# A change to a kernel

A Trainium2 kernel in Tile. Each change is traced through the code before it is run; then its result is given, and at the end why.

## The inputs

From the reference program:

~~~python
D_MODEL = 1024
BATCH = 1
SEQ = 512
DEPTH = 1
DEC_BATCH = 8
DEC_SEQ = 4
PAST_LEN = 1024
PAGE_SIZE = 128
HEAD_DIM = 64
NSA_HEADS = 8
NSA_KV_HEADS = 2
NSA_GROUP = NSA_HEADS // NSA_KV_HEADS
CMP_LEN = 32
CMP_STRIDE = 16
CMP_RATIO = CMP_LEN // CMP_STRIDE
CMP_HIDDEN = 64
SLC_BLOCK = 64
SLC_RATIO = SLC_BLOCK // CMP_STRIDE
N_SELECT = 16
WINDOW = 512
Q_BLOCK = 128
N_KV_SLOTS = 6
GLA_HEADS = 4
GLA_DK = 64
GLA_DV = 128
GLA_LOWRANK = 16
GLA_NORMALIZER = 16.0
GLA_CHUNK = 32
N_BUCKETS = 32
MAX_DISTANCE = 128
D_FF = ((8 * D_MODEL + 767) // 768) * 256
D_PLE = 256
EPS = 1e-6
NEG_INF = -1e30
FORCED_SCORE = 1e9
NSA_Q_DIM = NSA_HEADS * HEAD_DIM
NSA_KV_DIM = N_KV_SLOTS * NSA_KV_HEADS * HEAD_DIM
NSA_GATE_DIM = 3 * NSA_HEADS
GLA_QK_DIM = GLA_HEADS * GLA_DK
GLA_V_DIM = GLA_HEADS * GLA_DV
MIX_WIDTH = NSA_Q_DIM + GLA_V_DIM
IN_SPLITS = (NSA_Q_DIM, NSA_KV_DIM, NSA_GATE_DIM, GLA_QK_DIM, GLA_QK_DIM, GLA_V_DIM, GLA_LOWRANK, GLA_V_DIM)
IN_DIM = sum(IN_SPLITS)
~~~

The reference program's inputs, by name, type and shape:

~~~text
x_prompt: float32 [1, 512, 1024]
x_sample: float32 [8, 4, 1024]
cache_nsa_kv: float32 [1, 80, 128, 4, 2, 64]
cache_win_kv: float32 [1, 8, 512, 2, 2, 64]
state_gla: float32 [1, 8, 4, 64, 128]
page_table: int32 [8, 8]
p_prompt: float32 [1, 1, 512, 256]
p_sample: float32 [1, 8, 4, 256]
norm_mix: float32 [1, 1024]
w_in: float32 [1, 1024, 2856]
cmp_pe: float32 [1, 2, 32, 64]
cmp_w1: float32 [1, 2, 2048, 64]
cmp_w2: float32 [1, 2, 64, 64]
w_gk: float32 [1, 16, 256]
b_gk: float32 [1, 256]
gla_norm: float32 [1, 128]
w_o: float32 [1, 1024, 1024]
norm_ffn: float32 [1, 1024]
w_gate: float32 [1, 1024, 2816]
w_up: float32 [1, 1024, 2816]
w_down: float32 [1, 2816, 1024]
w_ple: float32 [1, 256, 1024]
norm_ple: float32 [1, 1024]
w_ple_gate: float32 [1, 1024, 1024]
rel_bias: float32 [32, 8]
norm_final: float32 [1024]
~~~

## The kernel

This version passes the check below. Parts that the changes do not touch are left out, as marked.

~~~python
from contextlib import ExitStack, nullcontext
import numpy as np
import concourse.bass as bass
import concourse.tile as tile
from concourse import mybir
from concourse._compat import with_exitstack
F32 = mybir.dt.float32
F32R = mybir.dt.float32r
I32 = mybir.dt.int32
AF = mybir.ActivationFunctionType
ALU = mybir.AluOpType
AX = mybir.AxisListType
D = 1024
SEQ = 512
NB = 8
NT = 4
NS = NB * NT
TT = SEQ + NS
PT, SC, NP = 2, 2, 6
HALF = ((0, 256), (256, TT))
KT = D // 128
NFF = 22
EPS = 1e-6
BIG = 1e30
FM_GLA = ("qg0", "qg1", "kg0", "kg1", "gg0", "gg1", "gg2", "gg3", "gl")
FM_NSA = ("kc", "vc", "ks", "kw", "q0", "q1", "q2", "q3")
FM = FM_GLA + FM_NSA
@with_exitstack
def kernel_body(ctx: ExitStack, tc: tile.TileContext, i: dict, o: dict):
    nc = tc.nc
    PE, ACT, DVE, POOL, SP = nc.tensor, nc.scalar, nc.vector, nc.gpsimd, nc.sync
    PSUM = bass.MemoryType.PSUM
    def pool(name, bufs=1, space=None, stack=ctx, side=None):
        kw = {"reuse_waits": "tile"}
        if space is not None:
            kw["space"] = space
        if side is not None:
            kw["side"] = side
        return stack.enter_context(tc.tile_pool(name=name, bufs=bufs, **kw))
    cst = pool("cst")
# ... lines 41 to 43 left out
    pe, sp = [None], [None]
    def mm(out, lhsT, rhs, start=True, stop=True):
        pe[0] = PE.matmul(out, lhsT, rhs, start=start, stop=stop)
    def proj_ps(name="pj"):
        return psp.tile([128, 512], F32, name=name, tag="pj")
    def load_x(t, hf):
        c0, c1 = HALF[hf]
        for k in range(0, KT, 4):
            SP.dma_start(t[:, k:k + 4, c0:c1], i["xT"][:, k:k + 4, c0:c1])
    def const(name, shape, dtype=F32, src=None):
        t = cst.tile(list(shape), dtype, name="c_" + name)
        SP.dma_start(t, i[name] if src is None else src)
        return t
    ones = cst.tile([128, 128], F32, name="ones")
    DVE.memset(ones, 1.0)
    mhalf = cst.tile([128, 4], F32, name="mhalf")
    DVE.memset(mhalf, -0.5)
    gcols = cst.tile([128, 4, KT], F32, name="gcols")
    pt = cst.tile([1, 64], I32, name="pt")
    ptb = cst.tile([128, 64], I32, name="ptb")
    pidx = cst.tile([128, 64], I32, name="pidx")
    issued = []
    def gather_page(dst, n, src):
        POOL.indirect_dma_start(out=dst, out_offset=None, in_=src.rearrange("a p c -> (a p) c"),
                                in_offset=bass.IndirectOffsetOnAxis(ap=pidx[:, n:n + 1], axis=0))
    def load_page(dst, n, src):
        def go():
            v = SP.value_load(pt[0:1, n:n + 1], min_val=0, max_val=src.shape[0] - 1)
            return SP.dma_start(dst, src[bass.ds(v, 1)].rearrange("a p c -> p (a c)"))
        if len(issued) < 4:
            issued.append(go())
        else:
            with tc.issue_after(issued[-4].ins):
                issued.append(go())
    third, count = [], [0, 0, 0]
    def fetch(src, n):
        own, b = (third[0], 1) if third and count[1] % 3 == 0 else (wp, 2)
        raw = own.tile([128, 1024], F32, name="wraw", bufs=b)
        count[1] += 1
        sp[0] = SP.dma_start(raw[:, :n], src)
        return raw
    def load_w(src, n, lo=None, dst=None, raw=None):
        raw = fetch(src, n) if raw is None else raw
        if dst is None:
            count[0] += 1
            own, b = (third[0], 1) if third and count[0] % 3 == 0 else (wp, 2)
            dst = [own.tile([128, 1024], F32R, name=name, bufs=b) for name in ("wh", "wl")]
        wh, wl = dst
        if lo is POOL:
            POOL.tensor_scalar(wh[:, :n], raw[:, :n], 1.0, 0.0, op0=ALU.mult, op1=ALU.add)
        else:
            ACT.copy(wh[:, :n], raw[:, :n])
        if lo is POOL:
            POOL.tensor_tensor(wl[:, :n], raw[:, :n], wh[:, :n], op=ALU.subtract)
        else:
            DVE.tensor_sub(wl[:, :n], raw[:, :n], wh[:, :n])
        return wh, wl
    def acc3(ps, n, w, wk, xh, xl, xk, hf, start, stop):
        c0, c1 = HALF[hf]
        wh, wl = w
        s = slice(wk * 128, (wk + 1) * 128)
        mm(ps[:, :n], wh[:, s], xh[:, xk, c0:c1], start=start, stop=False)
        mm(ps[:, :n], wh[:, s], xl[:, xk, c0:c1], start=False, stop=False)
        mm(ps[:, :n], wl[:, s], xh[:, xk, c0:c1], start=False, stop=stop)
    def proj(nk, xh, xl, hf, w):
        c0, c1 = HALF[hf]
        ps = proj_ps()
        for k in range(nk):
            acc3(ps, c1 - c0, w, k, xh, xl, k, hf, k == 0, k == nk - 1)
        return ps
    def sq_add(scr, acc, x, first):
        n = x.shape[-1]
        if first:
            ACT.activation(acc[:, :n], x, AF.Square)
        else:
            s = scr.tile([128, 288], F32, name="sq", bufs=2)
            ACT.activation(s[:, :n], x, AF.Square)
            DVE.tensor_add(acc[:, :n], acc[:, :n], s[:, :n])
    def rstd(scr, psn, accs, hf):
# ... lines 123 to 127 left out
        a = scr.tile([128, 4], F32, name="pst", bufs=2)
        r = scr.tile([128, 4], F32, name="prs", bufs=2)
        dg = scr.tile([128, 288], F32, name="ndg", bufs=2)
        for b, m, e in ((0, 128, 2), (2, 32, 3))[:hf + 1]:
            DVE.tensor_scalar(a[0:m, b:e], st[0:m, 2 * b:2 * e:2], 1.0 / D, EPS, op0=ALU.mult, op1=ALU.add)
            POOL.tensor_tensor(r[0:m, b:e], a[0:m, b:e], mhalf[0:m, b:e], op=ALU.pow)
            for z in range(b, e):
                DVE.tensor_scalar_mul(dg[0:m, 128 * z:128 * z + m], ident[0:m, 0:m], r[0:m, z:z + 1])
        return dg
    def bcast(psn, dg, hf):
        bc = psn("bc")
        mm(bc[:, 0:256], ones, dg[:, 0:256])
        if hf:
            mm(bc[:, 256:288], ones[0:32, :], dg[0:32, 256:288])
        return bc
    def norm_split(scr, h, bc, hf, g, xh, xl):
        c0, c1 = HALF[hf]
        n = c1 - c0
        r = scr.tile([128, 288], F32, name="nrs", bufs=2)
        ACT.copy(r[:, :n], bc[:, :n])
        for k in range(KT):
            t = scr.tile([128, 288], F32, name="xn", bufs=3)
            gk = gcols[:, g, k:k + 1]
            last = (POOL if k % 2 else DVE).tensor_tensor(t[:, :n], h[:, k, c0:c1], r[:, :n], op=ALU.mult)
            ACT.activation(xh[:, k, c0:c1], t[:, :n], AF.Copy, scale=gk)
            DVE.scalar_tensor_tensor(xl[:, k, c0:c1], t[:, :n], gk, xh[:, k, c0:c1], op0=ALU.mult, op1=ALU.subtract)
        return last, r
    nsa = ctx.enter_context(ExitStack())
    op_ = pool("op", stack=nsa)
    qF = op_.tile([128, NB, 32], F32, name="qF")
    POOL.memset(qF, 0.0)
    KTl = op_.tile([128, NB, 72], F32, name="KTl")
    VT = op_.tile([72, NB, 128], F32, name="VT")
    VCH = op_.tile([32, 2, 2, 64], F32R, name="VCH")
    GT = op_.tile([128, 4, 24], F32, name="GT")
    gate = [op_.tile([128, 4], F32, name=f"gate{z}") for z in range(2)]
    glr = op_.tile([64, TT], F32, name="glr")
    vnew = drp.tile([NS, 256], F32, name="vnew")
    biasd = drp.tile([128, 712], F32, name="biasd")
    lsd = drp.tile([128, 5, 256], F32, name="lsd")
    att_ = ctx.enter_context(ExitStack())
    ak = pool("ak", stack=att_)
    KD = [[ak.tile([128, 1056], F32R, name=f"KD{z}{g}") for g in range(2)] for z in range(2)]
    VHL = ak.tile([128, 4, 4, 2, 64], F32R, name="VHL")
    bia = ak.tile([128, 2496], F32, name="bia")
    band = bia[:, 0:2048].rearrange("p (h c) -> p h c", h=8)
    cb = bia[:, 2048:2496].rearrange("p (h c) -> p h c", h=8)
    rowv = ak.tile([128, 1], F32, name="rowv")
    psa = pool("psa", space=PSUM, stack=att_)
    def g1(name="g1"):
        return psa.tile([128, 512], F32, name=name, tag="sc", bufs=SC)
    xpool = ctx.enter_context(ExitStack())
    xp = pool("xp", stack=xpool, side="right")
    inp = ctx.enter_context(ExitStack())
    xh = xp.tile([128, KT, TT], F32R, name="xh")
    xl = xp.tile([128, KT, TT], F32R, name="xl")
    gx = pool("gx", stack=inp, side="right")
    xt = gx.tile([128, KT * TT], F32, name="x", tag="x")
    x = xt.rearrange("p (k t) -> p k t", k=KT)
    cpool = ctx.enter_context(ExitStack())
    cp = pool("cp", stack=cpool, side="right")
    first = ctx.enter_context(ExitStack())
    tp_ = pool("tp", stack=first)
    early = ctx.enter_context(ExitStack())
    np_ = pool("np", stack=early)
    SP.dma_start(gcols, i["gcols"])
    r_kc = fetch(i["win_fm"][FM.index("kc")], 1024)
    load_x(x, 0)
    load_x(x, 1)
    ident = const("ident", (128, 128))
    r_vc = fetch(i["win_fm"][FM.index("vc")], 1024)
    w_kc = load_w(None, 1024, raw=r_kc)
    xu = [np_.tile([128, KT, TT], F32R, name="xu" + z) for z in "hl"]
    for hf in range(2):
        c0, c1 = HALF[hf]
        for k in range(KT):
            gk, v = gcols[:, 0, k:k + 1], x[:, k, c0:c1]
            ACT.activation(xu[0][:, k, c0:c1], v, AF.Copy, scale=gk)
            DVE.scalar_tensor_tensor(xu[1][:, k, c0:c1], v, gk, xu[0][:, k, c0:c1], op0=ALU.mult, op1=ALU.subtract)
    w_vc = load_w(None, 1024, raw=r_vc)
    rb = []
    def input_norm(hf):
        c0, c1 = HALF[hf]
        n = c1 - c0
        sq = [np_.tile([128, 288], F32, name="sq", bufs=5) for _ in range(KT)]
        for k in range(KT):
            if k % 2:
                ACT.activation(sq[k][:, :n], x[:, k, c0:c1], AF.Square)
                DVE.tensor_add(sq[k][:, :n], sq[k - 1][:, :n], sq[k][:, :n])
            else:
                POOL.tensor_tensor(sq[k][:, :n], x[:, k, c0:c1], x[:, k, c0:c1], op=ALU.mult)
            if k % 4 == 3:
                DVE.tensor_add(sq[k][:, :n], sq[k - 2][:, :n], sq[k][:, :n])
        dg = rstd(np_, g1, sq[3::4], hf)
        return norm_split(np_, x, bcast(g1, dg, hf), hf, 0, xh, xl)
    def scaled(t, hf):
        c0, c1 = HALF[hf]
        DVE.tensor_mul(t[:, c0:c1], t[:, c0:c1], rb[hf][:, :c1 - c0])
    w1 = cp.tile([128, 2, 8, 128], F32, name="w1")
    SP.dma_start(w1, i["w1"])
    w2 = cp.tile([128, 64], F32, name="w2")
    SP.dma_start(w2, i["w2"])
    cpv = cp.tile([128, 2, 8, 66], F32, name="cpv")
    SP.dma_start(cpv[:, :, :, 64:66], i["pe"])
    hA = cp.tile([128, NB * 128 + 64], F32, name="hA")
    peb = cp.tile([128, 1], F32, name="peb")
    def page_block(b):
        pg = xc[:, 2048 * (b % 2):2048 * (b % 2) + 2048].rearrange("p (j c) -> p j c", j=8)
        with tc.issue_after(last.ins):
            for j in range(8):
                if j % 2:
                    load_page(pg[:, j, :], b * 8 + j, i["pgc"])
                else:
                    gather_page(pg[:, j, :], b * 8 + j, i["pgc"])
        return pg
    pages = []
    def block(b):
        pg = pages[b]
        for s in range(2):
            ps = g1("cps")
            with tc.issue_after(pe[0].ins):
                for k in range(8):
                    c = s * 128 + k * 16
                    mm(ps[:, :128], w1[:, s, k, :], pg[:, :, c:c + 16], start=k == 0, stop=k == 7)
            tmp = cp.tile([64, 2, 64], F32, name="ctmp", bufs=2)
            r0 = s * 64
            dst = hA[r0:r0 + 64, b * 128:b * 128 + 128].rearrange("p (g n) -> p g n", g=2)
            pv = ps[:, :128].rearrange("p (j g n) -> p g j n", j=8, g=2)
            ACT.copy(tmp.rearrange("p g (j n) -> p g j n", n=8), pv[64:128])
            ACT.copy(dst.rearrange("p g (j n) -> p g j n", n=8), pv[0:64])
            DVE.tensor_add(dst[:, :, 0:63], dst[:, :, 0:63], tmp[:, :, 1:64])
        if b + 2 < NB:
            pages.append(page_block(b + 2))
    def gelu2(ct, y, h):
        DVE.tensor_scalar_add(h, h, peb[:, 0:1])
        ACT.activation(ct, h, AF.Square)
        DVE.tensor_scalar(ct, ct, 0.044715, 1.0, op0=ALU.mult, op1=ALU.add)
        DVE.tensor_mul(ct, ct, h)
        ACT.activation(ct, ct, AF.Tanh, scale=float(np.sqrt(2.0 / np.pi)))
        DVE.scalar_tensor_tensor(y, ct, 1.0, h, op0=ALU.add, op1=ALU.mult)
    def compress_prompt():
        h = hA[:, 1024:1088]
        for s in range(2):
# ... lines 271 to 274 left out
            tmp = cp.tile([64, 66], F32, name="ptmp", bufs=2)
# ... lines 276 to 281 left out
        ct = cp.tile([128, 64], F32, name="ctp")
        y = cp.tile([128, 64], F32, name="yp")
# ... lines 284 to 298 left out
    def compress_pages():
        cty = gx.tile([128, KT * TT], F32, name="cty", tag="x")
# ... lines 301 to 312 left out
    DVE.memset(glr, 1.0)
    def fm_tile(name, evac, w=None, lo=None, then=None, xs=None):
        w = w or load_w(i["win_fm"][FM.index(name)], 1024, lo)
        for hf in range(2):
            c0, c1 = HALF[hf]
            evac(proj(KT, *(xs or (xh, xl)), hf, w), hf, c0, c1, c1 - c0)
            if then:
                then(hf)
    def tm_group(gi, evac, lo=None, then=None):
        w = [load_w(i["win_tm"][gi, kk], 1024, lo) for kk in range(2)]
        for t in range(5):
            c0 = 128 * t if t < 4 else TT - 128
            ps = proj_ps()
            for k in range(KT):
                wh, wl = w[k // 4]
                s = slice((k % 4) * 256, (k % 4) * 256 + 256)
                x0, x1 = xh[:, k, c0:c0 + 128], xl[:, k, c0:c0 + 128]
                mm(ps[:, :256], x0, wh[:, s], start=k == 0, stop=False)
                mm(ps[:, :256], x0, wl[:, s], start=False, stop=False)
                mm(ps[:, :256], x1, wh[:, s], start=False, stop=k == KT - 1)
            evac(ps, t)
            if then:
                then(t)
    def ev_c(s):
        raw = cp.tile([128, TT], F32, name="kraw", bufs=2)
        def then():
            for hf in range(2):
                scaled(raw, hf)
            ACT.dma_start(o["kv_fm"][s], raw)
            rv = raw[:, :SEQ].rearrange("p (n s t) -> p s n t", s=8, t=2)
            for g in range(2):
                for s2 in range(2):
                    DVE.tensor_copy(cpv[64 * s2:64 * s2 + 64, s, :, 32 * g:32 * g + 32],
                                    rv[64 * g:64 * g + 64, :, :, s2])
        def f(ps, hf, c0, c1, n):
            ACT.copy(raw[:, c0:c1], ps[:, :n])
        return f, then
    def ev_k(br, scale=None):
        raw = cp.tile([128, TT], F32, name="kraw", bufs=2)
        def f(ps, hf, c0, c1, n):
            ACT.copy(raw[:, c0:c1], ps[:, :n])
            src_, z0 = ps, 0
            if scale:
                scaled(raw, hf)
                src_, z0 = raw, c0
            a = 32 + 512 * br + 256 * hf
            for g in range(2):
                src = src_[64 * g:64 * g + 64, z0:z0 + 256]
                for q in range(2):
                    hv, lv = (KD[z][g][64 * q:64 * q + 64, a:a + 256] for z in range(2))
                    ACT.copy(hv, src)
                    DVE.tensor_sub(lv, src, hv)
            if hf:
                DVE.tensor_copy(KTl[:, :, 64 + 4 * br:68 + 4 * br],
                                src_[:, z0 + 256:z0 + 288].rearrange("p (b t) -> p b t", t=4))
                ACT.dma_start(o["kv_fm"][2 + br], raw)
        return f
    def ev_q(r):
        def f(ps, hf, c0, c1, n):
            for g in range(2):
                src = ps[64 * g:64 * g + 64, :256]
                hi = Q[g][64 * g:64 * g + 64, r, 256 * hf:256 * hf + 256]
                lo = Q[g][64 - 64 * g:128 - 64 * g, r, 256 * hf:256 * hf + 256]
                ACT.activation(hi, src, AF.Copy, scale=-0.125)
                DVE.scalar_tensor_tensor(lo, src, -0.125, hi, op0=ALU.mult, op1=ALU.subtract)
                if hf:
                    ACT.activation(qF[64 * g:64 * g + 64, :, 16 * g + 4 * r:16 * g + 4 * r + 4],
                                   ps[64 * g:64 * g + 64, 256:288].rearrange("p (b t) -> p b t", t=4),
                                   AF.Copy, scale=-0.125)
        return f
    def ev_v(ps, t):
        raw = cp.tile([128, 256], F32, name="vraw", bufs=2)
        if t < 4:
            ACT.copy(raw, ps[:, :256])
            ACT.dma_start(o["kv_tm"][128 * t:128 * t + 128], raw)
            pv = ps[:, :256].rearrange("p (a d) -> p a d", a=4)
            ACT.copy(VHL[:, t, :, 0, :], pv)
            DVE.tensor_sub(VHL[:, t, :, 1, :], pv, VHL[:, t, :, 0, :])
        else:
            ACT.copy(raw[0:32], ps[96:128, :256])
            ACT.dma_start(o["kv_tm"][SEQ:], raw[0:32])
            ACT.dma_start(vnew, raw[0:32])
            vv = vnew.rearrange("(b t) d -> t b d", t=4)
            for br in range(2):
                SP.dma_start(VT[64 + 4 * br:68 + 4 * br], vv[:, :, 128 * br:128 * br + 128])
    def ev_gl(ps, hf, c0, c1, n):
        ACT.copy(glr[32:48, c0:c1], ps[32:48, :n])
        ACT.activation(glr[0:24, c0:c1], ps[0:24, :n], AF.Tanh, scale=0.5)
    def gates():
        sel = cp.tile([24, 12], F32, name="sel")
        SP.dma_start(sel, i["sel"])
        ps = g1("gps")
        for q in range(4):
            PE.transpose(ps[:, 24 * q:24 * q + 24], glr[0:24, 128 * q:128 * q + 128], ident[0:24, 0:24])
        DVE.tensor_scalar(GT.rearrange("p a b -> p (a b)"), ps[:, 0:96], 0.5, 0.5, op0=ALU.mult, op1=ALU.add)
        sgS = cp.tile([24, NS], F32, name="sgS")
        DVE.tensor_scalar(sgS, glr[0:24, SEQ:], 0.5, 0.5, op0=ALU.mult, op1=ALU.add)
        for bg in range(2):
            gs = cp.tile([24, 4, 8, 4], F32, name="gs", bufs=2)
            DVE.tensor_mul(gs, sgS[:, 16 * bg:16 * bg + 16].rearrange("p (b t) -> p b t", t=4)[:, :, None, :].to_broadcast([24, 4, 8, 4]),
                           sel[:, 0:8][:, None, :, None].to_broadcast([24, 4, 8, 4]))
            ps = g1("gsp")
            mm(ps[:, 0:4], gs.rearrange("p b h t -> p (b h t)"), sel[:, 8:12])
            DVE.tensor_copy(gate[bg], ps[:, 0:4])
    def decays(dp):
        wgk = dp.tile([64, 256], F32, name="wgk")
        SP.dma_start(wgk[32:49, :], i["wgk"])
        ls = dp.tile([128, 5, 256], F32, name="ls")
        zm = dp.tile([128, 5, 256], F32, name="zm")
# ... lines 422 to 424 left out
            n = 128 if t < 4 else 32
            ps = g1("zps")
            mm(ps[:n, :256], glr[32:49, 128 * t:128 * t + n], wgk[32:49, :])
            ACT.activation(ls[:n, t, :], ps[:n, :256], AF.Abs)
            ACT.activation(ls[:n, t, :], ls[:n, t, :], AF.Exp, scale=-1.0)
            DVE.tensor_scalar(zm[:n, t, :], ps[:n, :256], 0.0, None, op0=ALU.min)
        ACT.activation(ls, ls, AF.Ln, bias=1.0)
        DVE.tensor_sub(ls, zm, ls)
        ACT.dma_start(lsd, ls)
    evs = [ev_c(z) for z in range(2)]
    fm_tile("kc", evs[0][0], w_kc, xs=xu)
    _, r = input_norm(0)
    rb.append(r)
    fm_tile("vc", evs[1][0], w_vc, xs=xu)
    last, r = input_norm(1)
    rb.append(r)
    for ev in evs:
        ev[1]()
    SP.dma_start(ptb, i["pt"].to_broadcast([128, 64]))
    SP.dma_start(pt, i["pt"])
    piota = const("piota", (128, 1))
    DVE.tensor_scalar(pidx, ptb, 128.0, piota[:, 0:1], op0=ALU.mult, op1=ALU.add)
    rel = tp_.tile([128, 8], F32, name="rel")
    r31 = tp_.tile([128, 8], F32, name="r31")
    for t in range(4):
        SP.dma_start(rel[32 * t:32 * t + 32], i["rel"])
    SP.dma_start(r31, i["rel"][31:32, :].to_broadcast([128, 8]))
    relm = tp_.tile([128, 2], F32, name="relm")
    SP.dma_start(relm, i["relm"])
    DVE.tensor_sub(rel, r31, rel)
    DVE.tensor_scalar(rel, rel, relm[:, 0:1], relm[:, 1:2], op0=ALU.mult, op1=ALU.add)
    dlt = tp_.tile([128, 4], F32, name="dlt")
    SP.dma_start(dlt, i["dlt"])
    ohp = tp_.tile([32, 1440], F32, name="ohp")
    SP.dma_start(ohp, i["ohp"])
    tab = tp_.tile([8, 1440], F32, name="tab")
    for z in range(3):
        ps = g1("tps")
        mm(ps[0:8, 0:480], rel[0:32, :], ohp[:, 480 * z:480 * z + 480])
        DVE.tensor_copy(tab[:, 480 * z:480 * z + 480], ps[0:8, 0:480])
    tabd = drp.tile([8, 1440], F32, name="tabd")
    SP.dma_start(tabd, tab)
    fm_tile("ks", ev_k(0, True), xs=xu)
    xc = gx.tile([128, KT * TT], F32, name="xc", tag="x")
    pages += [page_block(b) for b in range(2)]
    early.close()
    tp_ = pool("tq", stack=first)
    flip = tp_.tile([128, 128], F32, name="flip")
    SP.dma_start(flip, i["flip"])
    SP.dma_start(rowv, i["rowv"])
    rv = tp_.tile([128, 2496], F32, name="rv")
    SP.dma_start(rv[:, 0:2048].rearrange("p (h c) -> p h c", h=8),
                 bass.AP(tensor=tabd.tensor, offset=tabd.offset, ap=[[1, 128], [1440, 8], [1, 256]]))
    for pa in range(8):
        SP.dma_start(rv[16 * pa:16 * pa + 16, 2048:].rearrange("p (h c) -> p h c", h=8),
                     bass.AP(tensor=tabd.tensor, offset=tabd.offset + 384 + pa, ap=[[66, 16], [1440, 8], [1, 56]]))
    for z in range(5):
        ps = g1("fps")
        c0, c1 = 512 * z, min(512 * z + 512, 2496)
        mm(ps[:, :c1 - c0], flip, rv[:, c0:c1])
        ACT.copy(bia[:, c0:c1], ps[:, :c1 - c0])
    ohs = tp_.tile([128, 712], F32, name="ohs")
    SP.dma_start(ohs, i["ohs"])
    relS = tp_.tile([128, 4, 32], F32, name="relS")
    DVE.tensor_mul(relS[:, 0, :].rearrange("p (h t) -> p h t", t=4), rel[:, :, None].to_broadcast([128, 8, 4]),
                   dlt[:, None, :].to_broadcast([128, 8, 4]))
    DVE.tensor_copy(relS[:, 1:4, :], relS[:, 0:1, :].to_broadcast([128, 3, 32]))
    biasT = tp_.tile([128, 712], F32, name="biasT")
    for a, b in ((0, 512), (512, 712)):
        ps = g1("bps")
        mm(ps[:, 0:b - a], relS.rearrange("p a b -> p (a b)"), ohs[:, a:b])
        ACT.copy(biasT[:, a:b], ps[:, 0:b - a])
    SP.dma_start(biasd, biasT)
    block(0)
    compress_prompt()
    first.close()
    aq = pool("aq", stack=att_)
    Q = [aq.tile([128, 4, SEQ], F32R, name=f"Q{g}") for g in range(2)]
    fm_tile("kw", ev_k(1))
    block(1)
    block(2)
    fm_tile("gl", ev_gl)
    with ExitStack() as dcy:
        decays(pool("dp", stack=dcy))
    tm_group(0, ev_v, then=lambda t: block({1: 3, 3: 4}[t]) if t in (1, 3) else None)
    for r in range(3):
        fm_tile(f"q{r}", ev_q(r))
        block(5 + r)
    fm_tile("q3", ev_q(3))
    gates()
    compress_pages()
    cpool.close()
    gv = pool("gv", stack=inp, side="right")
    vg = gv.tile([128, 5, 512], F32, name="vg")
    gin = gx.tile([128, KT * TT], F32, name="gin", tag="x")
    qg = gin[:, 0:2 * TT].rearrange("p (a t) -> p a t", a=2)
    kg = gin[:, 2 * TT:4 * TT].rearrange("p (a t) -> p a t", a=2)
    om_n = gin[:, 4 * TT:].rearrange("p (a t) -> p a t", a=4)
    sq_ = pool("sq", stack=inp, side="right")
    pp_ = pool("pp", stack=att_, side="right")
    def ev_scaled(dst, idx, scale):
        def f(ps, hf, c0, c1, n):
            ACT.activation(dst[:, idx, c0:c1], ps[:, :n], AF.Copy, scale=scale)
        return f
    def ev_vg(gi):
        def f(ps, t):
            cs = slice((gi - 1) * 256, gi * 256)
            if t < 4:
                ACT.copy(vg[:, t, cs], ps[:, :256])
            else:
                ACT.copy(vg[0:32, 4, cs], ps[96:128, :256])
        return f
    def ttr(out, in0, in1, init, acc):
        DVE.tensor_tensor_reduce(out=out, in0=in0, in1=in1, scale=1.0, scalar=init, op0=ALU.add, op1=ALU.min, accum_out=acc)
    def unit(qb, g):
        n1 = 128 * (qb + 1)
        nn = min(256, n1)
        nf = n1 - nn
        mn = pp_.tile([128, 4, 8], F32, name="mnp", bufs=2)
        sm = pp_.tile([128, 4, 3, 2], F32, name="smp", bufs=2)
        sc = pp_.tile([128, 4, 3], F32, name="scp", bufs=2)
        POOL.memset(sm, 0.0)
        Ps = []
        def qk(ps, r, a, n):
            for z in range(2):
                mm(ps, Q[g][:, r, 128 * qb:128 * qb + 128], KD[z][g][:, a:a + n], start=z == 0, stop=z == 1)
        for r in range(4):
            P = pp_.tile([128, 544], F32, name="Pp", bufs=NP)
            P1 = P[:, 32 + n1:32 + 2 * n1] if qb < 2 else pp_.tile([128, 512], F32, name="Pq", bufs=5)[:, 0:n1]
            Ps.append((P, (P[:, 32:32 + n1], P1)))
        def first(r, C):
            ttr(Ps[r][0][:, 0:32], C, cb[:, 4 * g + r, 24 - 8 * qb:56 - 8 * qb], 3e38, mn[:, r, 0:1])
        if qb == 3:
            Z = g1("sc")
            for r in range(4):
                qk(Z[:, 32 * r:32 * r + 32], r, 0, 32)
            for r in range(4):
                first(r, Z[:, 32 * r:32 * r + 32])
        for r in range(4):
            hd = 4 * g + r
            P, Pv = Ps[r]
            X = g1("sc")
            if qb == 0:
                qk(X[:, 0:32], r, 0, 32)
                for z in range(2):
                    mm(X[:, 32:288], Q[g][:, r, 0:128], KD[z][g][:, 32:].rearrange("p (b c) -> p b c", b=2)[:, :, 0:128],
                       start=z == 0, stop=z == 1)
                first(r, X[:, 0:32])
                S2 = X[:, 32:160], X[:, 160:288]
            else:
                Y = g1("sc")
# ... lines 576 to 578 left out
                else:
                    qk(X[:, :32 + n1], r, 0, 32 + n1)
                    first(r, X[:, 0:32])
                    S2 = X[:, 32:32 + n1], Y[:, :n1]
                qk(Y[:, :n1], r, 544, n1)
# ... lines 584 to 589 left out
            for b in range(2):
# ... lines 591 to 593 left out
                ACT.activation(Pv[b][:, nf:], Pv[b][:, nf:], AF.Exp, bias=m[:, 1 + b:2 + b], scale=-1.0,
                               accum_out=sm[:, r, 1 + b, 1:2])
        DVE.tensor_reduce(sc, sm, axis=AX.X, op=ALU.add)
        DVE.reciprocal(sc, sc)
        DVE.tensor_mul(sc, sc, GT[:, qb, :].rearrange("p (b h r) -> p h r b", b=3, h=2)[:, g])
        if qb == 0:
            DVE.tensor_scalar_mul(sc[:, :, 0], sc[:, :, 0], rowv[:, 0:1])
        for r in range(4):
            P = Ps[r][0]
# ... lines 603 to 607 left out
        O = psa.tile([128, 512], F32, name="pO", tag="pO", bufs=1)
        blocks = [(None, None)] + [(kt, b) for b in range(2) for kt in range(qb + 1)]
        for z, (kt, b) in enumerate(blocks):
            tp = psa.tile([128, 512], F32, name="pT", tag="pT", bufs=PT)
            w = 32 if kt is None else 128
            for r in range(4):
                P, Pv = Ps[r]
                PE.transpose(tp[0:w, 128 * r:128 * r + 128],
                             P[:, 0:32] if kt is None else Pv[b][:, 128 * kt:128 * kt + 128], ident)
            ph = pp_.tile([128, 512], F32R, name="ph", bufs=3)
            pl = pp_.tile([128, 512], F32R, name="pl", bufs=3)
            ACT.copy(ph[0:w], tp[0:w])
            DVE.tensor_sub(pl[0:w], tp[0:w], ph[0:w])
            if kt is None:
                vst = VCH[:, g, :, :].rearrange("p a d -> p (a d)")
            else:
                vst = VHL[:, kt, 2 * b + g, :, :].rearrange("p a d -> p (a d)")
            mm(O, vst, ph[0:w], start=z == 0, stop=False)
            mm(O, vst, pl[0:w], start=False, stop=z == len(blocks) - 1)
            if z % 4 == 2:
                tick()
        tmp = pp_.tile([128, 512], F32, name="pOt", bufs=1)
# ... lines 630 to 633 left out
    biasS = pp_.tile([128, 712], F32, name="biasS")
    SP.dma_start(biasS, biasd)
    Gm = pp_.tile([128, 128], F32, name="Gm")
    SP.dma_start(Gm, i["Gm"])
    kc = pp_.tile([128, 14], F32, name="kc")
    SP.dma_start(kc, i["kc"])
    SG = []
    def ss(name):
        return psa.tile([128, 512], F32, name=name, tag="ss", bufs=1)
    def s_head(bg):
        P = sq_.tile([128, 1608], F32, name="Ps", bufs=2)
        mn = sq_.tile([128, 8], F32, name="mns", bufs=2)
        sm = sq_.tile([128, 16], F32, name="sms", bufs=2)
        ps = ss("stail")
        for b4 in range(4):
            mm(ps[32 * b4:32 * b4 + 32, 0:72], qF[:, 4 * bg + b4, :], KTl[:, 4 * bg + b4, :])
        DVE.tensor_tensor_reduce(out=P[:, 1536:1600], in0=ps[:, 0:64], in1=biasS[:, 640:704], scale=1.0, scalar=3e38,
                                 op0=ALU.add, op1=ALU.min, accum_out=mn[:, 0:1])
        DVE.tensor_add(P[:, 1600:1608], ps[:, 64:72], biasS[:, 704:712])
        DVE.tensor_reduce(mn[:, 1:3], P[:, 1600:1608].rearrange("p (b t) -> p b t", b=2), axis=AX.X, op=ALU.min)
# ... lines 654 to 657 left out
        ps = ss("simp")
        mm(ps[:, 0:64], Gm, pc)
        imp = pp_.tile([128, 64], F32, name="imp", bufs=2)
        ACT.copy(imp, ps[:, 0:64])
        im = imp.rearrange("p (k n) -> p k n", n=4)
        sl = sq_.tile([128, 4, 16], F32, name="sl", bufs=2)
        DVE.tensor_reduce(sl[:, 0, :], im[:, :, 0:3], axis=AX.X, op=ALU.add)
        DVE.scalar_tensor_tensor(sl[:, 1, 1:15], sl[:, 0, 1:15], 2.0, im[:, 1:15, 3], op0=ALU.mult, op1=ALU.add)
        DVE.tensor_add(sl[:, 1, 1:15], sl[:, 1, 1:15], im[:, 0:14, 3])
        DVE.tensor_reduce(mn[:, 5:6], sl[:, 1, 1:15], axis=AX.X, op=ALU.min)
# ... lines 668 to 673 left out
    def s_chunk(bg, c):
        P, pc, pen, mn, sm = SG[bg]
        ps = ss("sS")
        for b4 in range(4):
            b = 4 * bg + b4
            kt = pp_.tile([128, 512], F32, name="kch", bufs=2)
# ... lines 680 to 688 left out
        if c == 0:
            DVE.tensor_tensor_reduce(out=P[:, 0:512].rearrange("p (k c) -> p k c", c=64),
                                     in0=ps.rearrange("p (k c) -> p k c", c=64),
                                     in1=pen[:, 0:8, None].to_broadcast([128, 8, 64]), scale=1.0,
                                     scalar=mn[:, 1:2], op0=ALU.add, op1=ALU.min, accum_out=mn[:, 3:4])
        elif c == 1:
            DVE.tensor_add(P[:, 896:1024], ps[:, 384:512], biasS[:, 0:128])
            DVE.tensor_tensor_reduce(out=P[:, 512:896].rearrange("p (k c) -> p k c", c=64),
                                     in0=ps[:, 0:384].rearrange("p (k c) -> p k c", c=64),
                                     in1=pen[:, 8:14, None].to_broadcast([128, 6, 64]), scale=1.0,
                                     scalar=mn[:, 3:4], op0=ALU.add, op1=ALU.min, accum_out=mn[:, 7:8])
            pv = P[:, 896:1024].rearrange("p (k c) -> p k c", c=64)
            DVE.tensor_tensor_reduce(out=pv, in0=pv, in1=pen[:, 14:16, None].to_broadcast([128, 2, 64]), scale=1.0,
                                     scalar=mn[:, 7:8], op0=ALU.add, op1=ALU.min, accum_out=mn[:, 4:5])
        else:
            DVE.tensor_tensor_reduce(out=P[:, 1024:1536], in0=ps, in1=biasS[:, 128:640], scale=1.0,
                                     scalar=mn[:, 2:3], op0=ALU.add, op1=ALU.min, accum_out=mn[:, 5:6])
    def s_weights(bg):
        P, pc, pen, mn, sm = SG[bg]
        pieces = ((0, 1024, 1), (1024, 1536, 2), (1600, 1604, 1), (1604, 1608, 2))
        for z, (a, b, br) in enumerate(pieces):
            ACT.activation(P[:, a:b], P[:, a:b], AF.Exp, bias=mn[:, 3 + br:4 + br], scale=-1.0, accum_out=sm[:, 2 + z:3 + z])
        DVE.tensor_add(sm[:, 8:10], sm[:, 2:4], sm[:, 4:6])
        DVE.reciprocal(sm[:, 10:12], sm[:, 8:10])
        DVE.tensor_mul(sm[:, 12:14], sm[:, 10:12], gate[bg][:, 1:3])
        DVE.tensor_scalar_mul(pc, pc, gate[bg][:, 0:1])
        for a, b, br in pieces:
            DVE.tensor_scalar_mul(P[:, a:b], P[:, a:b], sm[:, 11 + br:12 + br])
    def s_scores():
        for bg in range(2):
            s_head(bg)
            for c in range(3):
                yield from s_chunk(bg, c)
            s_weights(bg)
    scores = s_scores()
    def tick(*_):
        next(scores, None)
    tick()
    unit(3, 0)
    fm_tile("kg0", ev_scaled(kg, 0, 1.0), lo=POOL, then=tick)
    unit(3, 1)
    unit(0, 0)
    unit(0, 1)
    fm_tile("kg1", ev_scaled(kg, 1, 1.0), lo=POOL, then=tick)
    unit(2, 0)
    fm_tile("qg0", ev_scaled(qg, 0, 0.125), lo=POOL, then=tick)
    tm_group(1, ev_vg(1), lo=POOL, then=tick)
    tick()
    unit(1, 0)
    fm_tile("qg1", ev_scaled(qg, 1, 0.125), lo=POOL, then=tick)
    unit(2, 1)
    unit(1, 1)
    tm_group(2, ev_vg(2), lo=POOL, then=tick)
    tick()
    for _ in scores:
        pass
    att_.close()
    psu = pool("psu", space=PSUM)
    psg = pool("psg", space=PSUM, stack=inp)
    def g1(name="g1"):
        return psg.tile([128, 512], F32, name=name, tag="g1", bufs=2)
    gz = pool("gz", stack=inp, side="right")
    om_g = gz.tile([128, 4, TT], F32, name="om_g")
    sp_ = pool("sp", stack=inp, side="right")
    gp = pool("gp", stack=nsa)
    def ev_silu(idx):
        def f(ps, hf, c0, c1, n):
            t = gz.tile([128, 288], F32, name="sth", bufs=2)
            ACT.activation(t[:, :n], ps[:, :n], AF.Tanh, scale=0.5)
            DVE.scalar_tensor_tensor(om_g[:, idx, c0:c1], t[:, :n], 1.0, ps[:, :n], op0=ALU.add, op1=ALU.mult)
        return f
    def s_values():
        for bg in range(2):
            P = SG[bg][0]
            O = psg.tile([128, 512], F32, name="sO", tag="sO", bufs=1)
            for kg_ in range(4):
                n = min(4, 13 - 4 * kg_)
                tp = proj_ps("sT")
                pT = sp_.tile([128, 512], F32, name="pT", bufs=2)
                for j in range(n):
                    kt = 4 * kg_ + j
                    w = 128 if kt < 12 else 72
                    PE.transpose(tp[0:w, 128 * j:128 * j + 128], P[:, 128 * kt:128 * kt + w], ident)
                if n == 4:
                    (ACT.copy if kg_ % 2 else DVE.tensor_copy)(pT, tp)
                else:
                    DVE.tensor_copy(pT[0:72, 0:128], tp[0:72, 0:128])
                for j in range(n):
                    kt = 4 * kg_ + j
                    w = 128
                    if kt < 8:
                        vt = sp_.tile([128, 4, 128], F32, name="vch", bufs=4)
# ... lines 781 to 786 left out
                    elif kt < 12:
                        vt = sp_.tile([128, 4, 128], F32, name="vch", bufs=4)
# ... lines 789 to 796 left out
            Os = sp_.tile([128, 128], F32, name="Os", bufs=2)
            ACT.copy(Os, O[:, 0:128])
            tp = g1("sOT")
            PE.transpose(tp[:, 0:128], Os, ident)
            for g in range(2):
                DVE.tensor_copy(om_n[64 * g:64 * g + 64, :, SEQ + 16 * bg:SEQ + 16 * bg + 16].rearrange("p r (b t) -> p b r t", t=4),
                                tp[64 * g:64 * g + 64, 0:128].rearrange("p (b h r t) -> p b h r t", b=4, h=2, r=4)[:, :, g])
    values = s_values()
    def tick(*_):
        next(values, None)
    tri = gp.tile([128, 3, 128], F32, name="tri")
    SP.dma_start(tri, i["tri"])
    tri4 = gp.tile([32, 3, 32], F32, name="tri4")
    SP.dma_start(tri4, i["tri4"])
    bmask = gp.tile([128, 8], F32, name="bmask")
    SP.dma_start(bmask, i["bmask"])
    glan = gp.tile([128, 1], F32, name="glan")
    SP.dma_start(glan, i["glan"])
    glah = gp.tile([128, 1], F32, name="glah")
    DVE.tensor_scalar_mul(glah, glan, 0.5)
    ls = gp.tile([128, 5, 256], F32, name="ls")
    SP.dma_start(ls, lsd)
    qs = gp.tile([128, 2, NS], F32, name="qs")
    qm = gp.tile([128, 2, 36 * NB], F32, name="qm")
    ksm = gp.tile([128, 2, NS], F32, name="ksm")
    kds = gp.tile([128, 2, NS], F32, name="kds")
    Es = gp.tile([128, 2, NS], F32, name="Es")
    POOL.memset(qm, 0.0)
    for ip in range(2):
# ... lines 826 to 829 left out
        Ens = gp.tile([128, 2, NS], F32, name="Ens", bufs=1)
# ... lines 831 to 838 left out
    atm = gp.tile([32, 4, 32], F32, name="atm")
    for hh in range(2):
# ... lines 841 to 844 left out
        DVE.tensor_mul(atm[:, hh::2, :], attps[0:32, 0:64].rearrange("p (h c) -> p h c", h=2),
                       tri4[:, 2:3, :].to_broadcast([32, 2, 32]))
    kdTp = g1("kdTp")
    kdT = gp.tile([32, 4, 64], F32, name="kdT")
# ... lines 849 to 851 left out
    vs3 = gp.tile([96, 512], F32R, name="vs3")
    kd3 = gp.tile([96, 4, 128], F32R, name="kd3")
# ... lines 854 to 863 left out
    oi = gp.tile([128, 128], F32, name="oi")
    ois = gp.tile([128, 128], F32, name="ois")
    oiq = psg.tile([128, 512], F32, name="oiq", tag="go", bufs=1)
    for ip in range(2):
        s01 = gp.tile([128, 17, 128], F32, name="s01", tag="S", bufs=2)
# ... lines 869 to 875 left out
        for z in range(2):
            U = psu.tile([128, 512], F32, name="U", tag="U", bufs=2)
            for hh in range(2):
                hd = 2 * ip + hh
                vb = gp.tile([96, 4, 128], F32R, name="vb", tag="atts", bufs=2)
                DVE.tensor_tensor(vb, vs3[:, hd * 128:hd * 128 + 128][:, None, :].to_broadcast([96, 4, 128]),
                                   bmask[0:96, 4 * z:4 * z + 4][:, :, None].to_broadcast([96, 4, 128]), op=ALU.mult)
                mm(U, kd3[:, hd, :], vb.rearrange("p b d -> p (b d)"), start=hh == 0, stop=hh == 1)
            for b in range(4 * z, 4 * z + 4):
                DVE.scalar_tensor_tensor(s1[:, b, :], s0[:, b, :], Es[:, ip, 4 * b + 3:4 * b + 4],
                                         U[:, (b % 4) * 128:(b % 4) * 128 + 128], op0=ALU.mult, op1=ALU.add)
        SP.dma_start(o["st_s"][:, ip], s1)
        tick()
# ... lines 889 to 893 left out
    sst = gp.tile([128, 4], F32, name="sst")
    ACT.activation(ois, oi, AF.Square, accum_out=sst[:, 0:1])
    DVE.tensor_scalar(sst[:, 1:2], sst[:, 0:1], 1.0 / 128, EPS, op0=ALU.mult, op1=ALU.add)
    POOL.tensor_tensor(sst[:, 2:3], sst[:, 1:2], mhalf[:, 0:1], op=ALU.pow)
    DVE.tensor_scalar_mul(oi, oi, sst[:, 2:3])
    oit = g1("oit")
    PE.transpose(oit[:, 0:128], oi, ident)
    og_s = gp.tile([128, 128], F32, name="og_s")
    ACT.activation(og_s, oit[:, 0:128], AF.Copy, scale=glah[:, 0:1])
    def split_o(k, hf):
        c0, c1 = HALF[hf]
        src = om_n[:, k, c0:c1] if k < 4 else om_g[:, k - 4, c0:c1]
        ACT.copy(xh2[:, k, c0:c1], src)
        DVE.tensor_sub(xl2[:, k, c0:c1], src, xh2[:, k, c0:c1])
    kdz = gp.tile([128, 4, 4, 128], F32, name="kdz")
    POOL.memset(kdz, 0.0)
    for ip in range(2):
# ... lines 911 to 914 left out
        E = gp.tile([128, SEQ], F32, name="E", bufs=2)
        En = gp.tile([128, SEQ], F32, name="En", bufs=2)
        X = gp.tile([128, SEQ], F32, name="X", bufs=2)
        ACT.activation(E, bps, AF.Exp)
        ACT.activation(En, bps, AF.Exp, scale=-1.0)
# ... lines 920 to 924 left out
        qe = gp.tile([128, SEQ], F32, name="qe", bufs=2)
# ... lines 926 to 929 left out
        S = gp.tile([128, 17, 128], F32, name="S", bufs=2)
# ... lines 931 to 936 left out
        for t in range(4):
            U = psu.tile([128, 512], F32, name="U", tag="U", bufs=2)
# ... lines 939 to 943 left out
            for c in range(4 * t, 4 * t + 4):
                DVE.scalar_tensor_tensor(S[:, c + 1, :], S[:, c, :], E[:, 32 * c + 31:32 * c + 32],
                                         U[:, (c % 4) * 128:(c % 4) * 128 + 128], op0=ALU.mult, op1=ALU.add)
            tick()
        for j in range(2):
            fm_tile(f"gg{2 * ip + j}", ev_silu(2 * ip + j), lo=POOL, then=tick)
        if ip:
            xh2 = xp.tile([128, KT, TT], F32R, name="xh2", tag="xh")
            xl2 = xp.tile([128, KT, TT], F32R, name="xl2", tag="xl")
            raw_o = [fetch(i["wo"][mt], 1024) for mt in range(2)]
        atts, ops = [], []
        for hh in range(2):
# ... lines 956 to 960 left out
            att = gp.tile([128, 4, 128], F32, name="atts", bufs=2)
            DVE.tensor_mul(att, attp.rearrange("p (t c) -> p t c", t=4),
                           tri[:, 2:3, :].to_broadcast([128, 4, 128]))
            atts.append(att)
        tick()
        if ip:
            w_wo = [load_w(None, 1024, raw=raw) for raw in raw_o]
            for k in range(6):
                split_o(k, 0)
        for hh in range(2):
# ... lines 971 to 973 left out
            op = psu.tile([128, 512], F32, name="U", tag="U", bufs=2) if hh else psg.tile([128, 512], F32, name="go", tag="go", bufs=1)
# ... lines 975 to 981 left out
        if ip:
            part = psu.tile([128, 512], F32, name="pk", tag="U", bufs=2)
            for k in range(6):
                acc3(part, HALF[0][1], w_wo[0], k, xh2, xl2, k, 0, k == 0, False)
        for hh in range(2):
            hd = 2 * ip + hh
            op = ops[hh]
            og = gp.tile([128, 4, 128], F32, name="og", bufs=2)
            so = gp.tile([128, 4, 128], F32, name="so", bufs=1)
            st = gp.tile([128, 12], F32, name="gst", bufs=2)
# ... lines 992 to 1014 left out
    h = hp_.tile([128, KT, TT], F32, name="h")
    xh = hp_.tile([128, KT, TT], F32R, name="xh3", tag="xh")
    xl = hp_.tile([128, KT, TT], F32R, name="xl3", tag="xl")
# ... lines 1018 to 1023 left out
    def pk(name="pk"):
        count[2] += 1
        own, tag = (psu, "U") if count[2] % 2 else (psf, "pk")
        return own.tile([128, 512], F32, name=name, tag=tag, bufs=2)
    def nm(name):
        return psf.tile([128, 512], F32, name=name, tag="nm", bufs=2)
    def residual(mt, hf, ps, acc):
        c0, c1 = HALF[hf]
        n = c1 - c0
        DVE.tensor_add(h[:, mt, c0:c1], h[:, mt, c0:c1], ps[:, :n])
        sq_add(fp, acc[hf], h[:, mt, c0:c1], mt == 0)
    def new_acc():
        return [fp.tile([128, 288], F32, name="acc2", bufs=4) for _ in range(2)]
    def stats(hf):
        return rstd(fp, nm, [acc[hf]], hf)
    def norm(dg, hf, g):
        norm_split(fp, h, bcast(nm, dg, hf), hf, g, xh, xl)
    def resident(src, n, mt, tag):
        dst = [wr.tile([128, n], F32R, name=f"{tag}{z}{mt}") for z in "hl"]
        return load_w(src, n, POOL if mt % 2 else None, dst)
    acc = new_acc()
    w = w_wo
    own = {z: wr.tile([128, 1024], F32R, name="wo" + z)
# ... lines 1047 to 1051 left out
    for hf in range(2):
# ... lines 1053 to 1066 left out
    hh = hd_.tile([128, NFF, TT], F32R, name="hh")
    hl = hd_.tile([128, NFF, TT], F32R, name="hl")
    for mt in range(NFF):
# ... lines 1070 to 1078 left out
        for hf in range(2):
# ... lines 1080 to 1088 left out
            t = fp.tile([128, 288], F32, name="ft", bufs=2)
            t2 = fp.tile([128, 288], F32, name="ft2", bufs=2)
# ... lines 1091 to 1099 left out
        def down(z, w, hf):
            c0, c1 = HALF[hf]
            for k in range(cuts[z], cuts[z + 1]):
                acc3(pss[hf], c1 - c0, w, k - cuts[z], hh, hl, k, hf, k == 0, k == NFF - 1)
        def load_down(z):
            return load_w(i["wd"][mt][:, 128 * cuts[z]:128 * cuts[z + 1]], 128 * (cuts[z + 1] - cuts[z]))
# ... lines 1106 to 1124 left out
    wple = [wr.tile([128, 2, 1024], F32R, name=f"wple{z}") for z in "hl"]
# ... lines 1126 to 1130 left out
    pr = pl_.tile([128, 2, TT], F32, name="pr")
    SP.dma_start(pr, i["pT"])
    prh = pl_.tile([128, 2, TT], F32R, name="prh")
    prl = pl_.tile([128, 2, TT], F32R, name="prl")
# ... lines 1135 to 1138 left out
    def finish(dg, hf):
        c0, c1 = HALF[hf]
        n = c1 - c0
        bc = bcast(nm, dg, hf)
        r = fp.tile([128, 288], F32, name="nrs", bufs=2)
        ACT.copy(r[:, :n], bc[:, :n])
        for k in range(0, KT, 2):
            y = pl_.tile([128, 2, 288], F32, name="y", bufs=4)
# ... lines 1147 to 1154 left out
    for hf in (1, 0):
        c0, c1 = HALF[hf]
        n = c1 - c0
        for mt in range(KT):
# ... lines 1159 to 1164 left out
            t = fp.tile([128, 288], F32, name="ft", bufs=2)
# ... lines 1166 to 1176 left out
        sq = fp.tile([128, 288], F32, name="sq", bufs=2)
# ... lines 1178 to 1180 left out
_INS = ("xT", "pT", "gcols", "pt", "ident", "win_fm", "win_tm", "wo", "wg", "wu", "wd", "wpg", "wple",
        "w1", "pe", "w2", "pgc", "pgk", "pgv", "wink", "winv", "s0", "wgk", "glan", "rel",
        "tri", "tri4", "bmask", "relm", "dlt", "piota", "rowv", "Gm", "kc", "ohp", "ohs", "sel", "flip")
_OUTS = {"yT": (128, 8, TT), "kv_fm": (4, 128, TT), "kv_tm": (TT, 256), "wk": (8, 128, 512), "wv": (2, 4, 128, 4, 128),
         "st_p": (4, 64, 128), "st_s": (128, 2, 8, 128)}
def _bucket(n):
    n = np.maximum(n, 0)
    nf = np.maximum(n, 1).astype(np.float32)
    large = 16 + (np.log(nf / np.float32(16)) / np.float32(np.log(8.0)) * 16).astype(np.int32)
    return np.where(n < 16, n, np.minimum(large, 31))
def _onehot(dist, masked):
    idx = np.where(masked, 31, np.where(_bucket(dist) == 31, -1, _bucket(dist)))
    return (idx[..., None, :] == np.arange(32)[:, None]).astype(np.float32)
# ... lines 1194 to 1225 left out
def _tiles(w):
    k, m = w.shape
    return w.reshape(k // 128, 128, m // 128, 128).transpose(2, 1, 0, 3).reshape(m // 128, 128, k)
# ... lines 1229 to 1246 left out
    d["win_fm"] = _tiles(np.concatenate(cols, 1))
# ... lines 1248 to 1285 left out
def _program():
    import concourse.bacc as _bacc
    nc = _bacc.Bacc("TRN2", target_bir_lowering=False, num_devices=1)
    return nc
def kernel(**inputs):
    from concourse.bass_utils import run_bass_kernel_spmd as _run
    nc = _program()
    arrays = _layout({k: np.asarray(v) for k, v in inputs.items()})
    ins = {k: nc.dram_tensor("in_" + k, a.shape, mybir.dt.from_np(a.dtype), kind="ExternalInput").ap()
           for k, a in arrays.items()}
    outs = {k: nc.dram_tensor("out_" + k, s, F32, kind="ExternalOutput").ap() for k, s in _OUTS.items()}
    with tile.TileContext(nc) as tc:
        kernel_body(tc, ins, outs)
    r = _run(nc, [{"in_" + k: a for k, a in arrays.items()}], core_ids=[0])
    return _returned({k: r.results[0]["out_" + k] for k in _OUTS})
~~~

## The check

Each version is built for the chip and then run in the instruction-level simulator with its race detector on. The run must end, and the outputs must be finite and agree with the reference within bounds. A version can fail by a data race, a semaphore race, a deadlock, NaN or inf, wrong values, a read of memory that it has not written, or a refusal by the build. The simulator fills memory that was never written with NaN and refuses most reads of bytes that still belong to an earlier tile. Tile gives a tile its slot at its first write; tiles of one tag take their slots in the order in which the code first writes them, while other ready work may be reordered; a deadlock over slots is found when the kernel is built.

## Change 1, to the kernel above

~~~diff
--- before.py
+++ after.py
@@ -187,7 +187,6 @@
     cpool = ctx.enter_context(ExitStack())
     cp = pool("cp", stack=cpool, side="right")
     first = ctx.enter_context(ExitStack())
-    tp_ = pool("tp", stack=first)
     early = ctx.enter_context(ExitStack())
     np_ = pool("np", stack=early)
     SP.dma_start(gcols, i["gcols"])
@@ -334,7 +333,7 @@
             if then:
                 then(t)
     def ev_c(s):
-        raw = cp.tile([128, TT], F32, name="kraw", bufs=2)
+        raw = cp.tile([128, TT], F32, name="kraw", bufs=3)
         def then():
             for hf in range(2):
                 scaled(raw, hf)
@@ -347,14 +346,9 @@
         def f(ps, hf, c0, c1, n):
             ACT.copy(raw[:, c0:c1], ps[:, :n])
         return f, then
-    def ev_k(br, scale=None):
-        raw = cp.tile([128, TT], F32, name="kraw", bufs=2)
-        def f(ps, hf, c0, c1, n):
-            ACT.copy(raw[:, c0:c1], ps[:, :n])
-            src_, z0 = ps, 0
-            if scale:
-                scaled(raw, hf)
-                src_, z0 = raw, c0
+    def ev_k(br, late=False):
+        raw = cp.tile([128, TT], F32, name="kraw", bufs=3)
+        def split(src_, z0, hf):
             a = 32 + 512 * br + 256 * hf
             for g in range(2):
                 src = src_[64 * g:64 * g + 64, z0:z0 + 256]
@@ -366,7 +360,15 @@
                 DVE.tensor_copy(KTl[:, :, 64 + 4 * br:68 + 4 * br],
                                 src_[:, z0 + 256:z0 + 288].rearrange("p (b t) -> p b t", t=4))
                 ACT.dma_start(o["kv_fm"][2 + br], raw)
-        return f
+        def then():
+            for hf in range(2):
+                scaled(raw, hf)
+                split(raw, HALF[hf][0], hf)
+        def f(ps, hf, c0, c1, n):
+            ACT.copy(raw[:, c0:c1], ps[:, :n])
+            if not late:
+                split(ps, 0, hf)
+        return f, then
     def ev_q(r):
         def f(ps, hf, c0, c1, n):
             for g in range(2):
@@ -431,15 +433,21 @@
         ACT.activation(ls, ls, AF.Ln, bias=1.0)
         DVE.tensor_sub(ls, zm, ls)
         ACT.dma_start(lsd, ls)
-    evs = [ev_c(z) for z in range(2)]
+    evs = [ev_c(0), ev_c(1), ev_k(0, True)]
     fm_tile("kc", evs[0][0], w_kc, xs=xu)
+    w_ks = load_w(i["win_fm"][FM.index("ks")], 1024)
     _, r = input_norm(0)
     rb.append(r)
     fm_tile("vc", evs[1][0], w_vc, xs=xu)
+    fm_tile("ks", evs[2][0], w_ks, xs=xu)
     last, r = input_norm(1)
     rb.append(r)
     for ev in evs:
         ev[1]()
+    xc = gx.tile([128, KT * TT], F32, name="xc", tag="x")
+    pages += [page_block(b) for b in range(2)]
+    early.close()
+    tp_ = pool("tp", stack=first)
     SP.dma_start(ptb, i["pt"].to_broadcast([128, 64]))
     SP.dma_start(pt, i["pt"])
     piota = const("piota", (128, 1))
@@ -457,6 +465,8 @@
     SP.dma_start(dlt, i["dlt"])
     ohp = tp_.tile([32, 1440], F32, name="ohp")
     SP.dma_start(ohp, i["ohp"])
+    ohs = tp_.tile([128, 712], F32, name="ohs")
+    SP.dma_start(ohs, i["ohs"])
     tab = tp_.tile([8, 1440], F32, name="tab")
     for z in range(3):
         ps = g1("tps")
@@ -464,11 +474,6 @@
         DVE.tensor_copy(tab[:, 480 * z:480 * z + 480], ps[0:8, 0:480])
     tabd = drp.tile([8, 1440], F32, name="tabd")
     SP.dma_start(tabd, tab)
-    fm_tile("ks", ev_k(0, True), xs=xu)
-    xc = gx.tile([128, KT * TT], F32, name="xc", tag="x")
-    pages += [page_block(b) for b in range(2)]
-    early.close()
-    tp_ = pool("tq", stack=first)
     flip = tp_.tile([128, 128], F32, name="flip")
     SP.dma_start(flip, i["flip"])
     SP.dma_start(rowv, i["rowv"])
@@ -500,7 +505,7 @@
     first.close()
     aq = pool("aq", stack=att_)
     Q = [aq.tile([128, 4, SEQ], F32R, name=f"Q{g}") for g in range(2)]
-    fm_tile("kw", ev_k(1))
+    fm_tile("kw", ev_k(1)[0])
     block(1)
     block(2)
     fm_tile("gl", ev_gl)
~~~

### Trace

1. The diff, hunk by hunk.
 - Hunk 1 drops the early `tp_ = pool("tp", stack=first)`.
 - Hunk 2 raises `kraw` in `ev_c` to `bufs=3`, one more [128, 544] F32 slot of 2176 bytes per partition.
 - Hunk 3 rewrites `ev_k`: the high/low split goes into `split(src_, z0, hf)`, and a deferred `then()` scales `raw` and splits it.
 - Hunk 4 makes `f` skip the split when `late`, and returns `f, then`.
 - Hunk 5 builds three evacuators, loads `w_ks` after the kc projection, runs the ks projection before `input_norm(1)`, and moves `xc`, `pages += ...`, `early.close()` and a new `tp` pool to a place just before `SP.dma_start(ptb, ...)`.
 - Hunk 6 adds an `ohs` tile and its DMA.
 - Hunk 7 removes the old ks/xc/pages/close/`tq` lines.
 - Hunk 8 uses `ev_k(1)[0]` for kw.

2. Pools of hunks 1, 5 and 7. `np_` now sits alone on the `first`/`early` stacks, is closed by `early.close()`, and `tp` opens afterwards. Formerly `tp` (about 11.6 KB of `rel`, `r31`, `relm`, `dlt`, `ohp`, `tab`) lay beside `np_`. The new `tp` holds those and `flip`, `rv`, `ohs`, `relS` and `biasT`, which formerly lay in `tq` at the same time as the old `tp`. Neither phase grows on this side; hunk 2's 2176 bytes are in `cp`, which is opened with `side="right"`. No name in `tp` is used before the pool opens: `rel = tp_.tile(...)` comes after it.

3. `kraw` slots. The code creates evs 0, 1 and 2 up front, and their first writes come from the `ACT.copy(raw[:, c0:c1], ...)` of kc, vc and ks, in that order. With 2 slots, ks's first write would have to wait for evs[0]'s last reader, which is issued later in `ev[1]()`. Does the third slot cover it? Three live tiles, three slots. The kw tile is a fourth; its first write comes after `ev_c(0)`'s `then`, whose readers have all been issued by then. No cycle.

4. Weight slots. `wraw`, `wh` and `wl` have 2 buffers in `wp`, since `third` is still empty. Order of first writes: w_kc, w_vc, w_ks. The third takes w_kc's slot, whose last readers are the kc matmuls in `fm_tile("kc", ...)`, issued before `load_w(... "ks")`. Then vc reads w_vc and ks reads w_ks. Closed by that order.

5. The deferred split. For hf=0, `split(raw, 0, 0)` reads raw columns 0:256 and writes KD at a = 32..288. For hf=1, z0=256 reads 256:512 and writes a = 288..544. The tail is `src_[:, 512:544]`, 32 columns seen as 8x4, into `KTl[:, :, 64:68]`. `ACT.dma_start(o["kv_fm"][2], raw)` follows both scalings. `scaled` needs `rb[0]` and `rb[1]`; both are appended before `for ev in evs: ev[1]()`, and the two `nrs` slots are still live, since `scaled` still reads them. The values match the old path, where `src_` was likewise the scaled `raw`. For kw, `split(ps, 0, hf)` repeats the old unscaled path with z0=0.

6. Does ks on `xu` still have its operands? `xu` in `np_` is written before `input_norm(0)`, and nothing rewrites it. `rstd` and `norm_split` use other tags of that pool. Sound.

7. `xc` takes tag `x` of `gx`, one slot, from `xt`. The last readers of x are the squares and multiplies of `input_norm(1)`, which now precede it in the code, as they did before. `last` is assigned by that call, so `tc.issue_after(last.ins)` has its instruction.

8. The pages themselves. `page_block(0)` runs j = 0..7. For j=0 it calls `gather_page(pg[:, 0, :], 0, i["pgc"])`, whose offsets are `ap=pidx[:, n:n + 1]`. For j=1 it calls `load_page`, whose `SP.value_load(pt[0:1, n:n + 1], ...)` reads `pt`. Who writes `pidx` and `pt` before that?

9. In the changed code the writers are `SP.dma_start(ptb, i["pt"].to_broadcast([128, 64]))`, `SP.dma_start(pt, i["pt"])` and `DVE.tensor_scalar(pidx, ptb, 128.0, piota[:, 0:1], ...)`. All three stand after the moved `pages += [page_block(b) for b in range(2)]`. Before the change they stood well ahead of it, with the table work and ks between. Could an earlier line fill them? At their creation, `pt = cst.tile([1, 64], I32, name="pt")` and `pidx = cst.tile([128, 64], I32, name="pidx")` have no DMA or memset, and no other printed line before the pages writes them. The left-out lines 123 to 127 belong to `rstd` and lines 271 to 298 to `compress_prompt`, which is called later; they are not relied on.

10. Could reordering save the reads? Tile derives its dependencies from the order in which the code names accesses, so a read ahead of the write makes the write wait for the read (WAR), not the other way round. `issue_after(last.ins)` only adds an edge to `last` and says nothing of `pt` or `pidx`. The first trip (b=0, j=0, n=0) reads `pidx[:, 0:1]` unwritten, and n=1 reads `pt[0:1, 1:2]` unwritten. A middle trip (b=0, j=5) does the same with `pt`, and the last of this batch (b=1, j=7, n=15) too. Later `page_block(2)` onward, called from `block(0)`, runs after the writes and is fine. So 16 accesses, 8 gathers and 8 register loads, read index bytes that nobody has written, on every schedule. Bytes never written hold the simulator's fill, and a tile also gets its slot only at its first write.

11. `ohs` in hunk 6. The old `ohs = tp_.tile([128, 712], ...)` and its DMA after the `fps` loop lie between hunks 7 and 8 and remain. Two tiles share one tag with one slot. The first is written by a DMA and never read, so its release follows that DMA, and the second DMA then fills the slot again before `bps` reads it. Redundant, with no wrong bytes.

12. PSUM. ks in `proj_ps` uses tag `pj` like any projection and is evacuated by one `ACT.copy` per half. Moving it between vc and `input_norm(1)` adds no new bank or accumulation group: each projection starts with `k == 0` and stops at `k == nk - 1`.

13. Forecast. The reshaped ks evacuation, the third `kraw` slot, the weight slots and the duplicate `ohs` hold up. The certain fault is that the first two page blocks use `pidx` and `pt` ahead of the DMAs and the tensor_scalar that fill them. The first to be met is the read of `pidx` or `pt` as never-written memory. A builder that refuses a read of a tile without a slot would surface the same fault earlier, but the printed lines show a read before any write.

Verdict before the run: it reads memory that it has not written, or goes out of bounds (chance of passing: 3 in 100).

### Result

The version read memory that it had not written, or went out of bounds.

~~~text
RuntimeError: Attempt to read data for sbuf tensor pt_71 (id: 9) accessed memory that's uninitialized
~~~

## Why change 1 failed

Another version passed the same check. Against the failing version:

~~~diff
--- before.py
+++ after.py
@@ -196,6 +196,10 @@
     ident = const("ident", (128, 128))
     r_vc = fetch(i["win_fm"][FM.index("vc")], 1024)
     w_kc = load_w(None, 1024, raw=r_kc)
+    SP.dma_start(ptb, i["pt"].to_broadcast([128, 64]))
+    SP.dma_start(pt, i["pt"])
+    piota = const("piota", (128, 1))
+    DVE.tensor_scalar(pidx, ptb, 128.0, piota[:, 0:1], op0=ALU.mult, op1=ALU.add)
     xu = [np_.tile([128, KT, TT], F32R, name="xu" + z) for z in "hl"]
     for hf in range(2):
         c0, c1 = HALF[hf]
@@ -448,10 +452,6 @@
     pages += [page_block(b) for b in range(2)]
     early.close()
     tp_ = pool("tp", stack=first)
-    SP.dma_start(ptb, i["pt"].to_broadcast([128, 64]))
-    SP.dma_start(pt, i["pt"])
-    piota = const("piota", (128, 1))
-    DVE.tensor_scalar(pidx, ptb, 128.0, piota[:, 0:1], op0=ALU.mult, op1=ALU.add)
     rel = tp_.tile([128, 8], F32, name="rel")
     r31 = tp_.tile([128, 8], F32, name="r31")
     for t in range(4):
~~~

The message names `pt`, an uninitialised read. The only lines that fill it and `pidx` are `SP.dma_start(pt, i["pt"])`, `SP.dma_start(ptb, ...)` and the `DVE.tensor_scalar(pidx, ptb, 128.0, piota[:, 0:1], ...)`. Change 1 moved `pages += [page_block(b) for b in range(2)]` above them. For b=0, j=0 the gather takes offsets from `pidx[:, 0:1]`; at j=1 `SP.value_load(pt[0:1, n:n + 1], ...)` reads `pt[0:1, 1:2]`. Neither holds data. Two blocks make 8 gathers and 8 value loads.

The deciding rule is in the code's order: Tile derives a dependency from accesses already traced, so the later DMA into `pt` waits for the read rather than feeding it, and `tc.issue_after(last.ins)` names only `last`. In the passing kernel these lines stood before the pages, with the table work and ks between.

The repair's first hunk puts the loads and the `tensor_scalar` right after `w_kc`, and its second removes the late copies. The reads then depend on their writers, so it cures the fault. A run on a chip would go wrong by the same order of lines: page numbers and gather offsets would come from whatever bytes lay there.

The trace in hindsight. Steps 8 to 10 decided it: they looked for the writer of `pt` and `pidx`, found it after the pages and showed that reordering cannot save the reads. The recount agrees: j odd gives 4 value loads and j even 4 gathers per block, 16 in the two blocks, with b=1, j=7 at n=15. The message settles that `pt` is the reported tile; `pidx` is unwritten at that point for the same reason, but it is not named. One slip in step 1 has no bearing on the verdict: it credits the deferred `then()` to hunk 3, while the diff adds it in hunk 4. The doubled `ohs` of step 11 stays in the passing version and did no harm in the simulator. No step rested on left-out lines.

To carry over. When prefetch code is moved earlier, list every index or offset tile it reads and check that the lines which write that tile moved ahead of it too; an ordering edge on an unrelated instruction does not fill them.
